# A change to a kernel

A Trainium2 kernel in Tile for eight cores. Each change is traced through the code before it is run; then its result is given, and at the end why.

## The inputs

From the reference program:

~~~python
D_MODEL = 1024
BATCH = 1
SEQ = 1024
DEPTH = 1
GRID_W = 64
N_MEM = 256
BRANCH_W = 256
N_BRANCH = 5
NA_HEADS = 4
NA_HD = 64
NA_KH = 8
NA_KW = 16
DA_HEADS = 4
DA_QK = 32
DA_V = 64
Q_BLOCK = 128
ALIBI_BASE = 8.0
POOL_WINDOWS = (2, 4, 8, 16)
POOL_GROUPS = 4
POOL_GC = 64
SG_CHUNK = 128
SG_GROUPS = 4
SG_GC = 64
MEM_HEADS = 4
MEM_HD = 64
N_SLABS = 15
SLAB_COLS = N_SLABS * BRANCH_W
IN_COLS = SLAB_COLS + N_BRANCH * D_MODEL
EPS = 1e-6
kernel_name = "gated_parallel_hybrid_encoder"
_first_inputs = setup_float32
_narrow_inputs = setup_float32
~~~

The reference program's inputs, by name, type and shape, before any split over the cores:

~~~text
x: bfloat16 [1, 1024, 1024]
mem: bfloat16 [1, 256, 1024]
norm_g: bfloat16 [1, 1024]
w_in: bfloat16 [1, 1024, 8960]
b_gate: bfloat16 [1, 5, 1024]
a_qn_g: bfloat16 [1, 64]
a_kn_g: bfloat16 [1, 64]
a_rpb: bfloat16 [1, 4, 15, 31]
b_qn_g: bfloat16 [1, 32]
b_kn_g: bfloat16 [1, 32]
b_lam_q1: bfloat16 [1, 32]
b_lam_k1: bfloat16 [1, 32]
b_lam_q2: bfloat16 [1, 32]
b_lam_k2: bfloat16 [1, 32]
b_sub_g: bfloat16 [1, 64]
c_w: bfloat16 [1, 4, 64, 64]
c_scale: bfloat16 [1, 256]
d_ln_g: bfloat16 [1, 256]
d_ln_b: bfloat16 [1, 256]
d_ws: bfloat16 [1, 4, 128, 128]
d_bs: bfloat16 [1, 4, 128]
m_norm_g: bfloat16 [1, 1024]
m_wkv: bfloat16 [1, 1024, 512]
m_qn_g: bfloat16 [1, 64]
m_kn_g: bfloat16 [1, 64]
w_branch: bfloat16 [1, 5, 256, 1024]
w_out: bfloat16 [1, 1024, 1024]
~~~

## The kernel

This version passes the check below. Parts that the changes do not touch are left out, as marked.

~~~python
import numpy as np
import concourse.bass as bass
from concourse import mybir
from concourse.libnrt import get_dma_mask_from_physical
from concourse.replica_groups import CoreAddress, logical_to_physical_core_id
BF = mybir.dt.bfloat16
F32 = mybir.dt.float32
FH = mybir.dt.float16
A = mybir.AluOpType
AF = mybir.ActivationFunctionType
X = mybir.AxisListType.X
EPS = 1e-6
NEG = -1e30
PAD = 8
U0 = 896
ALIAS = {"wout": "xt", "MK": "xt", "tg": "wS", "acc": "mt", "wBd": "memT", "pmT": "wkv"}
SIZE = {"xt": 8192, "wS": 6144, "mt": 2048, "memT": 2048, "wkv": 1024}
def input_shard_spec():
    return {}
def _tables():
    mask = np.full((2, 128, 4, 12, 64), NEG, np.float32)
    for half in range(2):
# ... lines 23 to 48 left out
def kernel(tc, ins, outs):
# ... lines 50 to 57 left out
    scratch = nc.dram_tensor("rpb_pad", [24, 160], BF)
    def rv(eng, expr, lo, hi):
        return nc.s_assert_within(eng.snap(expr), lo, hi, skip_runtime_bounds_check_because="partition id is below 8")
    sp, act, pool_e = nc.sync, nc.scalar, nc.gpsimd
    p_sp = sp.partition_id()
# ... lines 63 to 65 left out
    pe_half = rv(nc.tensor, pe_c & 1, 0, 1)
# ... lines 67 to 74 left out
    EN = mybir.EngineType
    with ExitStack() as es:
        es.enter_context(tc.manual_schedule(engines={EN.PE, EN.Activation, EN.DVE, EN.Pool, EN.SP}))
        cp = es.enter_context(tc.sbuf_pool(name="cp", bufs=1))
        wk = es.enter_context(tc.sbuf_pool(name="wk", bufs=2))
        pp = es.enter_context(tc.psum_pool(name="pp", bufs=1))
        def psum(tag, shape, dt=F32, bufs=1):
            return pp.tile(shape, dt, name=tag, tag=tag, bufs=bufs)
        def mm():
            return psum("mm", [128, 512], F32, 2)
        def mmt(dt):
            return psum("mm", [128, 1024], dt, 2)
        def ss():
            return psum("s", [128, 1024], F32, 2)
        def tps():
            return psum("tp", [128, 1024], BF, 1)
        shared = {}
        def const(name, shape, dt):
            tag = ALIAS.get(name, name)
            if tag in SIZE:
                t = shared.setdefault(tag, None) or cp.tile([128, SIZE[tag]], BF, name=tag, tag=tag)
                shared[tag] = t
                n = int(np.prod(shape[1:])) * (2 if dt == F32 else 1)
                f = t[:, 0:n]
                f = f if dt == BF else f.bitcast(dt)
                if len(shape) == 3:
                    f = f.rearrange("p (a b) -> p a b", a=shape[1])
                if len(shape) == 4:
                    f = f.rearrange("p (a b c) -> p a b c", a=shape[1], b=shape[2])
                if len(shape) == 5:
                    f = f.rearrange("p (a b c d) -> p a b c d", a=shape[1], b=shape[2], c=shape[3])
                return f
            return cp.tile(shape, dt, name=name, tag=tag)
# ... lines 108 to 113 left out
        epsc = const("epsc", [128, 1], F32)
# ... lines 115 to 118 left out
        ht = const("ht", [128, 8, 1024 + 2 * PAD], FH)
        NB = const("NB", [128, 4, 12, 64], BF)
        U = const("U", [128, U0 + 1024], F32)
# ... lines 122 to 127 left out
        sp.dma_start(out=xt[:, 0], in_=xv[:, 0])
        act.dma_start(out=gcol[:, 0], in_=ins["norm_g"][0].rearrange("(a p) -> p a", p=128))
        sp.dma_start(out=xt[:, 1], in_=xv[:, 1])
# ... lines 131 to 134 left out
        ident_b, blk_b, blk64_b, flip_b = (mats[:, i, :] for i in range(4))
        ident_ht = const("ident_h", [128, 128], FH)
        ident_h = ident_ht[:]
        wv = w2[:, 0:3840].rearrange("(a p) (s c) -> p a s c", p=128, c=256)
        def col(eng, src, p0, n, j):
            eng.dma_start(out=cols[p0:p0 + n, j:j + 1], in_=src.rearrange("(p o) -> p o", o=1))
        def load_pair(j, s0, step):
            for i in range(2):
                sp.dma_start(out=wS[:, :, j, i], in_=wv[:, :, s0 + step * i, bass.ds(sp_h * 64, 64)])
        def wpair(k, j):
            return wS[:, k, j].rearrange("p a b -> p (a b)")
        load_pair(1, 1, 4)
        load_pair(0, 0, 4)
        sp.dma_start(out=scratch[bass.ds(4 + 4 * sp_half, 15), 48:79], in_=ins["a_rpb"][0][bass.ds(sp_h, 1)].rearrange("o a b -> (o a) b"))
        sp.dma_start(out=slp[:], in_=t_slope[bass.ds(p_sp, 1), 0].partition_broadcast(128))
        load_pair(2, 2, 4)
        pool_e.iota(U[:], pattern=[[-1, U0 + 1024]], base=U0, channel_multiplier=1, allow_small_or_imprecise_dtypes=True)
        pool_e.memset(ht[:, :, 0:PAD], 0.0)
        pool_e.memset(ht[:, :, 1024 + PAD:], 0.0)
        colf = const("colf", [128, 8], F32)
        ssx = const("ssx", [128, 10], F32)
        rx = const("rx", [128, 10], F32)
        gx = const("gx", [128, 8, 128], BF)
        junk = wk.tile([128, 1024], BF, name="junk", tag="junk", bufs=1)
        kT = const("kT", [128, 1024], FH)
        qT = const("qT", [128, 512], FH)
        v = const("v", [128, 8, 128], BF)
        def row_sq(src, j):
            act.activation(junk[:], src, AF.Square, accum_out=ssx[:, j:j + 1])
            nc.vector.tensor_scalar(ssx[:, j:j + 1], ssx[:, j:j + 1], 1.0 / 1024, EPS, A.mult, A.add)
            pool_e.tensor_tensor(rx[:, j:j + 1], ssx[:, j:j + 1], nhalf[:, 0:1], A.pow)
        def row_scale(src, j):
            nc.vector.tensor_scalar(src.bitcast(FH), src, rx[:, j:j + 1], None, A.mult)
        def x_scale(n):
            row_scale(xt[:, n], n)
            tp = mmt(FH) if n % 3 else psum("tp", [128, 1024], FH, 1)
            tp = tp[:].rearrange("p (k q) -> p k q", k=8)
            for k in range(8):
                nc.tensor.transpose(tp[:, k], xt[:, n, 128 * k:128 * k + 128].bitcast(FH), ident_h)
            return tp
        def kproj(t, ks_):
            for k in ks_:
                nc.tensor.matmul(kp[:, 512 * t:512 * t + 512], lhsT=wpair(k, 1), rhs=ht[:, k, PAD + 512 * t:PAD + 512 * t + 512], start=k == 0, stop=k == 7)
        def vproj(t):
            ps = mm()
            for i in range(4):
                for k in range(8):
                    nc.tensor.matmul(ps[:, 128 * i:128 * i + 128], lhsT=ht[:, k, PAD + 128 * (4 * t + i):PAD + 128 * (4 * t + i) + 128], rhs=wpair(k, 2), start=k == 0, stop=k == 7)
            yield
            nc.vector.tensor_copy(v[:, 4 * t:4 * t + 4].rearrange("p a b -> p (a b)"), ps[:])
        def sq_of(ps, n, lo=0, hi=128):
            sq = wk.tile([128, 512], BF, name="sq", tag="sq")
            act.activation(sq[lo:hi, :n], ps, AF.Square)
            return sq
        small = [(ins["a_kn_g"], 0, 64, 1), (ins["b_kn_g"], 64, 32, 1), (ins["b_kn_g"], 96, 32, 1),
                 (ins["a_qn_g"], 0, 64, 0), (ins["b_qn_g"], 64, 32, 0), (ins["b_qn_g"], 96, 32, 0)]
        kp = ss()
        tps_ = {}
        nc.vector.tensor_copy(gx[:], gcol[:, 0].unsqueeze(2).broadcast_to([128, 8, 128]))
        nc.vector.tensor_copy(ident_ht[:], mats[:, 0])
        for n in range(10):
            if n < 8:
# ... lines 197 to 200 left out
                else:
                    for j, nm in enumerate(("b_lam_q1", "b_lam_k1", "b_lam_q2", "b_lam_k2")):
                        if j // 2 == n - 6:
                            pool_e.dma_start(out=lamb[:, j], in_=ins[nm][0].partition_broadcast(128))
            if 1 <= n <= 8:
                tps_[n - 1] = x_scale(n - 1)
            if n >= 2:
                nc.vector.tensor_tensor(ht[:, :, PAD + 128 * n - 256:PAD + 128 * n - 128], tps_[n - 2], gx[:], A.mult)
            if n == 7:
                kproj(0, range(0, 4))
            if n == 8:
                kproj(0, range(4, 8))
        MK = const("MK", [128, 4, 768], BF)
# ... lines 214 to 217 left out
        bgb = const("bgb", [128, 5], BF)
# ... lines 219 to 223 left out
        bgf = const("bgf", [128, 5], F32)
        wBab = const("wBab", [128, 4, 1024], BF)
        wBcm = const("wBcm", [128, 4, 1024], BF)
        xo = const("xo", [128, 2, 512], BF)
# ... lines 228 to 231 left out
        sp.dma_start(out=MK[:], in_=t_mask[bass.ds(sp_half, 1)].rearrange("o p (t f) -> (o p) t f", t=4))
        load_pair(4, 8, 5)
        sp.dma_start(out=gcol[:, 1], in_=ins["m_norm_g"][0].rearrange("(a p) -> p a", p=128))
        sp.dma_start(out=mt[:], in_=ins["mem"][0].rearrange("(a p) d -> p a d", p=128))
# ... lines 236 to 242 left out
        sp.dma_start(out=bgb[:], in_=ins["b_gate"][0].rearrange("i (s n) -> s n i", n=128)[bass.ds(p_sp, 1)].rearrange("o n i -> (o n) i"))
# ... lines 244 to 246 left out
        xov = x2.rearrange("(half pc r j) n -> pc half j r n", half=2, pc=2, r=8)
        GSET = ((2, 4, 3), (0, 1))
        def load_g(i):
            sp.dma_start(out=wG[:, :, i], in_=gv[:, :, i, bass.ds(p_sp * 128, 128)])
        load_g(2)
        sp.dma_start(out=invt[:], in_=t_inv[bass.ds(p_sp, 1)].rearrange("o f -> (o f)").partition_broadcast(64))
        load_g(4)
        sp.dma_start(out=cwb[:], in_=ins["c_w"][0][bass.ds(sp_h, 1)].rearrange("o c e -> (o c) e"))
        sp.dma_start(out=cols[0:64, 5:6], in_=ins["c_scale"][0].rearrange("(h p) -> h p", p=64)[bass.ds(sp_h, 1)].rearrange("o p -> p o"))
# ... lines 256 to 260 left out
        sp.dma_start(out=wsb[:], in_=ins["d_ws"][0].rearrange("g p s -> p g s"))
        sp.dma_start(out=lng[:, 0], in_=ins["d_ln_g"][0].partition_broadcast(128))
        sp.dma_start(out=lng[:, 1], in_=ins["d_ln_b"][0].partition_broadcast(128))
        sp.dma_start(out=bsb[:], in_=ins["d_bs"][0].rearrange("g p -> p g"))
        for tile_, lo, br in ((wBcm, 0, 2), (wBcm, 64, 4), (wBab, 0, 0), (wBab, 64, 1)):
            sp.dma_start(out=tile_[lo:lo + 64], in_=wbv[br].rearrange("(h p) n -> p h n", p=64))
        own = PAD + pe_half * 512
        act.activation(U[:], U[:], AF.Abs, scale=slp[:, 0:1])
        ks = ss()
        def kss(t):
            sq = sq_of(kp[:, 512 * t:512 * t + 512], 512)
            nc.tensor.matmul(ks[:, 512 * t:512 * t + 512], lhsT=blk_b, rhs=sq[:], start=True, stop=True)
        nc.vector.tensor_copy(colf[:, 0:2], cols[:, 0:2])
        nc.vector.tensor_scalar(colf[0:64, 0:1], colf[0:64, 0:1], 0.125, None, A.mult)
        nc.vector.tensor_scalar(colf[64:128, 0:1], colf[64:128, 0:1], 32 ** -0.5, None, A.mult)
        qp = psum("o", [128, 512], F32, 1)
        kproj(1, range(8))
        kss(0)
        for k in range(8):
            nc.tensor.matmul(qp[:], lhsT=wpair(k, 0), rhs=ht[:, k, bass.ds(own, 512)], start=k == 0, stop=k == 7)
        kss(1)
        rk = wk.tile([128, 1024], F32, name="sb", tag="sb")
        rq = wk.tile([128, 1024], F32, name="sb", tag="sb")
        sq = sq_of(qp[:], 512)
        v0 = vproj(0)
        next(v0)
        act.activation(rk[:], ks[:], AF.Ln, bias=epsc[:, 0:1])
        qs = psum("tp", [128, 512], F32, 1)
        nc.tensor.matmul(qs[:], lhsT=blk_b, rhs=sq[:], start=True, stop=True)
        act.activation(rq[:, :512], qs[:], AF.Ln, bias=epsc[:, 0:1])
        act.activation(rk[:], rk[:], AF.Exp, scale=-0.5)
        act.activation(rq[:, :512], rq[:, :512], AF.Exp, scale=-0.5)
        for _ in v0:
            pass
        for t in range(2):
            sl = slice(512 * t, 512 * t + 512)
            nc.vector.scalar_tensor_tensor(kT[:, sl], kp[:, sl], colf[:, 1:2], rk[:, sl], A.mult, A.mult)
        nc.vector.scalar_tensor_tensor(qT[:], qp[:], colf[:, 0:1], rq[:, :512], A.mult, A.mult)
        lm = const("lm", [128, 8], F32)
        lj = const("lj", [128, 32], F32)
        def lam_ops():
            for j in range(2):
                nc.vector.tensor_tensor_reduce(lj[:], lamb[:, 2 * j], lamb[:, 2 * j + 1], 1.0, 0.0, A.mult, A.add, lm[:, j:j + 1])
            act.activation(lm[:, 2:4], lm[:, 0:2], AF.Exp)
            nc.vector.tensor_tensor(lm[:, 4:5], lm[:, 3:4], lm[:, 2:3], A.subtract)
            nc.vector.tensor_scalar(lm[:, 4:5], lm[:, 4:5], 0.2, None, A.subtract)
        yab = [const(f"yab{i}", [128, 256], BF) for i in range(2)]
# ... lines 308 to 318 left out
        cc = es.enter_context(tc.collective(replica_groups=[list(range(8))], shared_outs=dsts, sems=11))
        def a2a(sem, dst, src):
            cc.remote_dma_broadcast_einops(dst, src, remote_sem=cc.sems[sem], rearrange="R p S f -> S p R f")
            cc.wait_inc(cc.sems[sem], 16, acquire=[dst])
        def send(sem, dst, src):
            a2a(sem, dst[:], src[:].rearrange("p (s j) -> p s j", s=8))
        htp = [ht[:, k, PAD:PAD + 1024].rearrange("p (f c q) -> p c f q", f=2, c=2) for k in range(8)]
        gz = {}
        def zgate(pair, name):
            ps = mm()
            for k in range(8):
                nc.tensor.matmul(ps[:], lhsT=wpair(k, pair), rhs=ht[:, k, bass.ds(own, 512)], start=k == 0, stop=k == 7)
            yield
            th = wk.tile([128, 528], F32, name="th", tag="f512", bufs=3)
            act.activation(th[:, :512], ps[:], AF.Tanh, scale=0.5)
            gz[name] = const(name, [128, 512], BF)
            nc.vector.scalar_tensor_tensor(gz[name][:], th[:, :512], 1.0, ps[:], A.add, A.mult)
        def gates(st, pc):
            buf = tg[2 * st + pc].rearrange("p s (i f j) -> p i f s j", f=2, j=32)
            for n, i in enumerate(GSET[st]):
                ps = mm()
                for k in range(8):
                    nc.tensor.matmul(ps[:].rearrange("p (f q) -> p f q", f=2), lhsT=wG[:, k, i], rhs=htp[k][:, pc], start=k == 0, stop=k == 7)
                yield
                act.activation(buf[:, n], ps[:].rearrange("p (f s j) -> p f s j", f=2, s=8), AF.Tanh, bias=bgf[:, i:i + 1], scale=0.5)
            a2a(5 + 2 * st + pc, g_all[2 * st + pc][:], tg[2 * st + pc])
        def gview(i, pc):
            st = 0 if i in GSET[0] else 1
            n = GSET[st].index(i)
            return g_all[2 * st + pc][:, :, 64 * n:64 * n + 64]
        mqT = const("mqT", [128, 512], FH)
        cxs = const("cxs", [64, 528], F32)
        cs = const("cs", [64, 530], F32)
        ones = const("ones", [64, 528], BF)
        memT = const("memT", [128, 8, 256], FH)
        mkT = const("mkT", [128, 256], FH)
        mks_ = const("mks_", [128, 256], F32)
        mv = const("mv", [128, 2, 64], BF)
        side = {}
        def cxmq():
            nc.vector.tensor_copy(gx[:], gcol[:, 1].unsqueeze(2).broadcast_to([128, 8, 128]))
            side["mqs"] = mqs = wk.tile([128, 528], F32, name="mqs", tag="f512", bufs=3)
            for g in range(2):
                ps = mm()
                for k in range(8):
                    nc.tensor.matmul(ps[:, 0:264], lhsT=wpair(k, 4), rhs=ht[:, k, bass.ds(pe_half * 512 + 264 * g, 264)], start=k == 0, stop=k == 7)
                row_sq(mt[:, g], 8 + g)
                yield
                act.activation(cxs[:, 264 * g:264 * g + 264], ps[0:64, 0:264], AF.Copy)
                nc.vector.tensor_copy(mqs[64:128, 264 * g:264 * g + 264], ps[64:128, 0:264])
                row_scale(mt[:, g], 8 + g)
        def memkv():
            nc.vector.tensor_copy(colf[:, 2:5], cols[:, 2:5])
            nc.vector.tensor_scalar(colf[64:128, 2:3], colf[64:128, 2:3], 0.125, None, A.mult)
            nc.vector.tensor_scalar(colf[64:128, 4:5], colf[64:128, 4:5], 0.8, None, A.mult)
            mqs = side["mqs"]
            for i in range(2):
                tp = mmt(FH)[:].rearrange("p (k q) -> p k q", k=8)
                for k in range(8):
                    nc.tensor.transpose(tp[:, k], mt[:, i, 128 * k:128 * k + 128].bitcast(FH), ident_h)
                yield
                nc.vector.tensor_tensor(memT[:, :, 128 * i:128 * i + 128], tp, gx[:], A.mult)
            mkp = mm()
# ... lines 382 to 389 left out
            rq = wk.tile([128, 528], F32, name="rq", tag="f512", bufs=3)
# ... lines 391 to 399 left out
            rk = wk.tile([128, 528], F32, name="rk", tag="f512", bufs=3)
# ... lines 401 to 406 left out
        def mattn():
            pm = wk.tile([128, 1024], BF, name="junk", tag="junk", bufs=1)
# ... lines 409 to 418 left out
            for t in range(4):
                nc.vector.tensor_scalar(pm[:, 256 * t:256 * t + 256], pm[:, 256 * t:256 * t + 256], mst[:, 2, t:t + 1], None, A.mult)
            yield
            pmT = const("pmT", [128, 2, 512], BF)
            tp = mmt(BF)
            tpv = tp[:].rearrange("p (j q) -> p j q", j=2)
            for t in range(4):
                for j in range(2):
# ... lines 427 to 434 left out
            for c in range(2):
                sl = slice(256 * c, 256 * c + 256)
                nc.vector.tensor_tensor(ycm[c][64:128], o[64:128, sl], gz["cm"][64:128, sl], A.mult)
        def cbranch_a():
            nc.vector.tensor_copy(colf[:, 5:6], cols[:, 5:6])
            nc.vector.tensor_scalar(bgf[:], bgb[:], 0.5, None, A.mult)
            nc.vector.tensor_tensor_scan(cs[:, 1:529], ones[:], cxs[:], 0.0, A.mult, A.add)
            dl = wk.tile([64, 512], F32, name="dl", tag="f512", bufs=3)
            nc.vector.tensor_tensor(dl[:], cs[:, bass.ds(dv_w2 + PAD, 512)], cs[:, bass.ds(PAD - dv_w2, 512)], A.subtract)
            pool_e.tensor_tensor(dl[:], dl[:], invt[:], A.mult)
            side["dlb"] = dlb = const("dlb", [64, 512], BF)
            pool_e.tensor_tensor(dlb[:], dl[:], cxs[:, 8:520], A.subtract)
            return iter(())
        def cbranch_b():
            ps = mm()
            nc.tensor.matmul(ps[0:64, :], lhsT=cwb[:], rhs=side["dlb"][:], start=True, stop=True)
            yield
            for c in range(2):
                sl = slice(256 * c, 256 * c + 256)
                nc.vector.scalar_tensor_tensor(ycm[c][0:64], ps[0:64, sl], colf[0:64, 5:6], gz["cm"][0:64, sl], A.mult, A.mult)
            for pc in range(2):
                send(1 + pc, ycm_all[pc], ycm[pc])
        def dbranch():
            wsT = const("wsT", [128, 4, 128], BF)
            tp = mmt(BF)
            for g in range(4):
                nc.tensor.transpose(tp[:, 128 * g:128 * g + 128], wsb[:, g], ident_b)
            uvp = mm()
            for k in range(8):
                nc.tensor.matmul(uvp[:], lhsT=ht[:, k, bass.ds(PAD + pe_c * 128, 128)], rhs=wD[:, k, 0:512], start=k == 0, stop=k == 7)
            yield
            nc.vector.tensor_copy(wsT[:].rearrange("p a b -> p (a b)"), tp[:, 0:512])
            uvz = mm()
            for k in range(8):
                nc.tensor.matmul(uvz[:, 0:256], lhsT=ht[:, k, bass.ds(PAD + pe_c * 128, 128)], rhs=wD[:, k, 512:768], start=k == 0, stop=k == 7)
            duv = const("duv", [128, 512], F32)
            act.activation(duv[:], uvp[:], AF.Gelu_apprx_tanh)
            du, dv = duv[:, 0:256], duv[:, 256:512]
            yield
            dz = const("dz", [128, 256], F32)
            act.activation(dz[:], uvz[:, 0:256], AF.Tanh, scale=0.5)
# ... lines 476 to 497 left out
            yd = const("yd", [128, 256], BF)
            nc.vector.tensor_tensor(yd[:], du, dz[:], A.mult)
            yield
            tp = mmt(BF)
            for j in range(2):
                nc.tensor.transpose(tp[:, 128 * j:128 * j + 128], yd[:, 128 * j:128 * j + 128], ident_b)
            yield
            for rep in range(2):
                nc.vector.tensor_copy(yd8[:, 4 * rep:4 * rep + 4].rearrange("p s (a j) -> p a s j", a=2), tp[:, 0:256].rearrange("p (a s j) -> p a s j", a=2, s=4))
            a2a(0, yd_all[:], yd8[:])
        acc_ = const("acc", [128, 2, 8, 64], F32)
        wBd = const("wBd", [128, 2, 1024], BF)
        wout = const("wout", [128, 8, 1024], BF)
        def nv(t):
            return t[:].rearrange("p (n q) -> p n q", n=8)
        def f512(name):
            return wk.tile([128, 8, 64], F32, name=name, tag="f512", bufs=3)
        def pair_mm(pa, pb, w, yv):
            for n in range(8):
                for h in range(4):
                    for p_, lo in ((pa, 0), (pb, 64)):
                        nc.tensor.matmul(p_[:, 64 * n:64 * n + 64], lhsT=w[lo:lo + 64, h, 128 * n:128 * n + 128], rhs=yv[lo:lo + 64, h], start=h == 0, stop=h == 3)
        def cm_branches(pc):
            acc = acc_[:, pc]
            pc_, pm_ = mm(), mm()
            pair_mm(pc_, pm_, wBcm, ycm_all[pc][:].rearrange("p (h f) j -> p h f j", f=2))
            yield
            nc.vector.scalar_tensor_tensor(acc, gview(2, pc), 1.0, nv(pc_), A.add, A.mult)
            tm = f512("tm")
            nc.vector.scalar_tensor_tensor(tm[:], gview(4, pc), 1.0, nv(pm_), A.add, A.mult)
            pool_e.tensor_tensor(acc, acc, tm[:], A.add)
        def d_branch_mm(pc):
            acc = acc_[:, pc]
            pd_ = mm()
            ydv = yd_all[:].rearrange("p (f c b) (a j) -> p b c f a j", f=2, c=2, a=2)
            for n in range(8):
                for j in range(2):
                    rhs = ydv[:, bass.ds(pe_par, 1), pc, :, j].rearrange("p o f j -> p (o f) j")
                    nc.tensor.matmul(pd_[:, 64 * n:64 * n + 64].rearrange("p (f j) -> p f j", f=2), lhsT=wBd[:, j, 128 * n:128 * n + 128], rhs=rhs, start=j == 0, stop=j == 1)
            yield
            tm = f512("tm")
            nc.vector.scalar_tensor_tensor(tm[:], gview(3, pc), 1.0, nv(pd_), A.add, A.mult)
            pool_e.tensor_tensor(acc, acc, tm[:], A.add)
        mg = [const(f"mg{i}", [128, 8, 64], BF) for i in range(2)]
        def tail(pc):
            pa, pb = mm(), mm()
            pair_mm(pa, pb, wBab, yab_all[pc][:].rearrange("p (h f) j -> p h f j", f=2))
            yield
            t1, t2 = f512("t1"), f512("t2")
            for n in range(0, 8, 4):
                sl = slice(n, n + 4)
                for tt, gi, p_ in ((t1, 0, pa), (t2, 1, pb)):
                    nc.vector.scalar_tensor_tensor(tt[:, sl], gview(gi, pc)[:, sl], 1.0, p_[:, 64 * n:64 * n + 256].rearrange("p (n q) -> p n q", n=4), A.add, A.mult)
                nc.vector.tensor_tensor(t1[:, sl], t1[:, sl], acc_[:, pc, sl], A.add)
                nc.vector.tensor_tensor(mg[pc][:, sl], t1[:, sl], t2[:, sl], A.add)
            yield
            ps = mm()
            for k in range(8):
                for nh in range(2):
                    nc.tensor.matmul(ps[64 * nh:64 * nh + 64, :], lhsT=mg[pc][:, k], rhs=wout[:, k, 512 * nh:512 * nh + 512], start=k == 0, stop=k == 7)
            yield
# ... lines 559 to 573 left out
        SPAN = ((0, 5), (0, 6), (0, 6), (1, 6))
        nst = const("nst", [128, 4, 4], F32)
        dst = const("dst", [128, 4, 16], F32)
        osb = [const(f"osb{t}", [128, 128], BF) for t in range(4)]
        S, P, PT, O = {}, {}, {}, {}
        def p_tile():
            return wk.tile([128, 1024], BF, name="P", tag="P", bufs=4)
        def n_scores(t):
            j0, j1 = SPAN[t]
            n = 128 * (j1 - j0)
            s = S["n", t] = ss()
            nbv = NB[:, t].rearrange("p a b -> p (a b)")
            for a0 in range(0, n, 512):
                a1 = min(n, a0 + 512)
                nc.tensor.matmul(s[:, a0:a1], lhsT=flip_b, rhs=nbv[:, 128 * j0 + a0:128 * j0 + a1], start=True, stop=False)
                if t == 0:
                    nc.tensor.matmul(s[:, a0:a1], lhsT=flip_b, rhs=MK[:, t, 128 * j0 + a0:128 * j0 + a1], start=False, stop=False)
                nc.tensor.matmul(s[:, a0:a1], lhsT=qT[0:64, 128 * t:128 * t + 128], rhs=kT[0:64, bass.ds(pe_half * 256 + 128 * j0 + a0, a1 - a0)], start=False, stop=True)
        def n_soft(t):
            n = 128 * (SPAN[t][1] - SPAN[t][0])
            s = S["n", t]
            nc.vector.tensor_reduce(nst[:, t, 1:2], s[:, :n], X, A.max, negate=True)
            p = P["n", t] = p_tile()
            act.activation(p[:, :n], s[:, :n], AF.Exp, bias=nst[:, t, 1:2], accum_out=nst[:, t, 2:3])
        def n_tr(t):
            n = 128 * (SPAN[t][1] - SPAN[t][0])
            tp = tps()
            for j in range(n // 128):
                nc.tensor.transpose(tp[:, 128 * j:128 * j + 128], P["n", t][:, 128 * j:128 * j + 128], ident_b)
            pT = PT["n", t] = wk.tile([128, 1024], BF, name="pT", tag="pT")
            act.activation(pT[:, :n], tp[:, :n], AF.Copy)
        def n_pv(t):
            j0, j1 = SPAN[t]
            o = psum("o", [128, 64], F32, 1)
            for j in range(j0, j1):
                nc.tensor.matmul(o[:], lhsT=PT["n", t][:, 128 * (j - j0):128 * (j - j0) + 128], rhs=v[:, bass.ds(pe_half * 2 + j, 1), 0:64].rearrange("p o e -> p (o e)"), start=j == j0, stop=j == j1 - 1)
            nc.vector.reciprocal(nst[:, t, 3:4], nst[:, t, 2:3])
            nc.vector.tensor_scalar(osb[t][:, 0:64], o[:], nst[:, t, 3:4], None, A.mult)
        def d_scores(t, m):
            s = S[m, t] = ss()
            lo = 64 + 32 * m
            for a in range(2):
                nc.tensor.matmul(s[:, 512 * a:512 * a + 512], lhsT=qT[lo:lo + 32, 128 * t:128 * t + 128], rhs=kT[lo:lo + 32, 512 * a:512 * a + 512], start=True, stop=True, tile_position=(lo, 0))
        off0 = U0 - dv_half * 512
        def d_soft(t, m):
            st = dst[:, t]
            sb = wk.tile([128, 1024], F32, name="sb", tag="sb")
            nc.vector.tensor_tensor_reduce(sb[:], S[m, t][:], U[:, bass.ds(off0 - 128 * t, 1024)], 1.0, -3e38, A.subtract, A.max, st[:, m:m + 1])
            nc.vector.tensor_scalar(st[:, 2 + m:3 + m], st[:, m:m + 1], -1.0, None, A.mult)
            p = P[m, t] = p_tile()
            act.activation(p[:], sb[:], AF.Exp, bias=st[:, 2 + m:3 + m], accum_out=st[:, 4 + m:5 + m])
        def d_mix(t):
            st = dst[:, t]
            nc.vector.reciprocal(st[:, 6:8], st[:, 4:6])
            nc.vector.scalar_tensor_tensor(st[:, 8:9], st[:, 4:5], lm[:, 4:5], st[:, 7:8], A.mult, A.mult)
            nc.vector.tensor_scalar(P[1, t][:], P[1, t][:], st[:, 8:9], None, A.mult)
            nc.vector.tensor_tensor(P[0, t][:], P[0, t][:], P[1, t][:], A.add)
        def d_tr(t):
            tp = tps()
            for j in range(8):
                nc.tensor.transpose(tp[:, 128 * j:128 * j + 128], P[0, t][:, 128 * j:128 * j + 128], ident_b)
            pT = PT["d", t] = wk.tile([128, 1024], BF, name="pT", tag="pT")
            act.activation(pT[:], tp[:], AF.Copy)
        def d_pv(t):
            st = dst[:, t]
            o = psum("o", [128, 64], F32, 1)
            for j in range(8):
                nc.tensor.matmul(o[:], lhsT=PT["d", t][:, 128 * j:128 * j + 128], rhs=v[:, j, 64:128], start=j == 0, stop=j == 7)
            ob = O[t] = wk.tile([128, 64], F32, name="ob", tag="ob")
            oj = wk.tile([128, 64], F32, name="oj", tag="oj")
            nc.vector.tensor_scalar(ob[:], o[:], st[:, 6:7], None, A.mult)
            nc.vector.tensor_tensor_reduce(oj[:], ob[:], ob[:], 1.0, 0.0, A.mult, A.add, st[:, 9:10])
            nc.vector.tensor_scalar(st[:, 9:10], st[:, 9:10], 1.0 / 64, EPS, A.mult, A.add)
            pool_e.tensor_tensor(st[:, 10:11], st[:, 9:10], nhalf[:, 0:1], A.pow)
        def ab_out(t):
            nc.vector.tensor_scalar(osb[t][:, 64:128], O[t][:], dst[:, t, 10:11], None, A.mult)
            tp = tps()
            nc.tensor.transpose(tp[:, 0:128], osb[t][:], ident_b)
            pc, q = t // 2, t % 2
            nc.vector.scalar_tensor_tensor(yab[pc][:, 128 * q:128 * q + 128], tp[:, 0:128], colf[:, 4:5], gz["ab"][:, 128 * t:128 * t + 128], A.mult, A.mult)
            if q == 1:
                send(3 + pc, yab_all[pc], yab[pc])
        def late_loads():
            sp.dma_start(out=wBd[:], in_=wbv[3].rearrange("(h p) n -> p h n", p=128))
            sp.dma_start(out=wout[:], in_=ins["w_out"][0].rearrange("(a p) n -> p a n", p=128))
            for pc in range(2):
                for nh in range(2):
                    for hf in range(2):
                        src = xov[pc, hf, :, bass.ds(p_sp, 1), 512 * nh:512 * nh + 512].rearrange("j o n -> j (o n)")
                        sp.dma_start(out=xo[64 * nh + 32 * hf:64 * nh + 32 * hf + 32, pc], in_=src)
            return iter(())
        fill = [vproj(1), cxmq(), memkv(), zgate(3, "ab"), zgate(5, "cm"), cbranch_a, late_loads, mattn(), cbranch_b(),
                gates(0, 0), gates(1, 0), gates(0, 1), dbranch(), gates(1, 1), cm_branches(0), d_branch_mm(0), tail(0), cm_branches(1), d_branch_mm(1)]
        def pump(n=1):
            while fill and n:
                g = fill[0]
                if callable(g):
                    g = fill[0] = g()
                try:
                    next(g)
                    n -= 1
                except StopIteration:
                    fill.pop(0)
        n_scores(0)
        d_scores(0, 1)
        pool_e.memset(ones[:], 1.0)
        pool_e.memset(cs[:, 0:1], 0.0)
        pump()
        for t in range(5):
            if t < 4:
                n_soft(t)
                if t == 0:
                    lam_ops()
                    for j in range(1, 4):
                        nbt = NB[:, j].rearrange("p b c -> p (b c)")
                        pool_e.tensor_tensor(nbt, nbt, MK[:, j], A.add)
            if t:
                d_mix(t - 1)
            if 1 < t:
                ab_out(t - 2)
            pump()
            if t < 4:
                d_scores(t, 0)
            if t:
                d_tr(t - 1)
            if t < 4:
                d_soft(t, 1)
            pump()
            if t < 4:
                n_tr(t)
                d_soft(t, 0)
            if t:
                d_pv(t - 1)
            pump()
            if t < 4:
                n_pv(t)
            if t < 3:
                n_scores(t + 1)
                d_scores(t + 1, 1)
            pump()
        ab_out(3)
        pump(100)
        for _ in tail(1):
            pass
~~~

## The check

Each version is built for the chip and then run in the instruction-level simulator with its race detector on. The run must end, and the outputs must be finite and agree with the reference within bounds. A version can fail by a data race, a semaphore race, a deadlock, NaN or inf, wrong values, a read of memory that it has not written, or a refusal by the build. The simulator fills memory that was never written with NaN and refuses most reads of bytes that still belong to an earlier tile. Tile gives a tile its slot at its first write; tiles of one tag take their slots in the order in which the code first writes them, while other ready work may be reordered; a deadlock over slots is found when the kernel is built.

## Change 1, to the kernel above

~~~diff
--- before.py
+++ after.py
@@ -80,10 +80,8 @@
         pp = es.enter_context(tc.psum_pool(name="pp", bufs=1))
         def psum(tag, shape, dt=F32, bufs=1):
             return pp.tile(shape, dt, name=tag, tag=tag, bufs=bufs)
-        def mm():
-            return psum("mm", [128, 512], F32, 2)
-        def mmt(dt):
-            return psum("mm", [128, 1024], dt, 2)
+        def mm(tag="mn", dt=F32):
+            return psum(tag, [128, 512 if dt == F32 else 1024], dt, 1)
         def ss():
             return psum("s", [128, 1024], F32, 2)
         def tps():
@@ -148,6 +146,13 @@
         sp.dma_start(out=scratch[bass.ds(4 + 4 * sp_half, 15), 48:79], in_=ins["a_rpb"][0][bass.ds(sp_h, 1)].rearrange("o a b -> (o a) b"))
         sp.dma_start(out=slp[:], in_=t_slope[bass.ds(p_sp, 1), 0].partition_broadcast(128))
         load_pair(2, 2, 4)
+        ones = const("ones", [64, 528], BF)
+        nc.vector.memset(ones[:], 1.0)
+        wrm = psum("o", [128, 512], F32, 1)
+        def warm(n):
+            for _ in range(n):
+                nc.tensor.matmul(wrm[:], lhsT=ones[:, 0:128], rhs=ones[:, bass.ds(pe_half * 8, 512)], start=True, stop=True)
+        warm(11)
         pool_e.iota(U[:], pattern=[[-1, U0 + 1024]], base=U0, channel_multiplier=1, allow_small_or_imprecise_dtypes=True)
         pool_e.memset(ht[:, :, 0:PAD], 0.0)
         pool_e.memset(ht[:, :, 1024 + PAD:], 0.0)
@@ -167,16 +172,16 @@
             nc.vector.tensor_scalar(src.bitcast(FH), src, rx[:, j:j + 1], None, A.mult)
         def x_scale(n):
             row_scale(xt[:, n], n)
-            tp = mmt(FH) if n % 3 else psum("tp", [128, 1024], FH, 1)
+            tp = mm(("tp", "mm", "mn")[n % 3], FH)
             tp = tp[:].rearrange("p (k q) -> p k q", k=8)
             for k in range(8):
                 nc.tensor.transpose(tp[:, k], xt[:, n, 128 * k:128 * k + 128].bitcast(FH), ident_h)
             return tp
         def kproj(t, ks_):
             for k in ks_:
-                nc.tensor.matmul(kp[:, 512 * t:512 * t + 512], lhsT=wpair(k, 1), rhs=ht[:, k, PAD + 512 * t:PAD + 512 * t + 512], start=k == 0, stop=k == 7)
+                nc.tensor.matmul((kp0, kp1)[t][:], lhsT=wpair(k, 1), rhs=ht[:, k, PAD + 512 * t:PAD + 512 * t + 512], start=k == 0, stop=k == 7)
         def vproj(t):
-            ps = mm()
+            ps = mm(("mm", "mn")[t])
             for i in range(4):
                 for k in range(8):
                     nc.tensor.matmul(ps[:, 128 * i:128 * i + 128], lhsT=ht[:, k, PAD + 128 * (4 * t + i):PAD + 128 * (4 * t + i) + 128], rhs=wpair(k, 2), start=k == 0, stop=k == 7)
@@ -188,7 +193,7 @@
             return sq
         small = [(ins["a_kn_g"], 0, 64, 1), (ins["b_kn_g"], 64, 32, 1), (ins["b_kn_g"], 96, 32, 1),
                  (ins["a_qn_g"], 0, 64, 0), (ins["b_qn_g"], 64, 32, 0), (ins["b_qn_g"], 96, 32, 0)]
-        kp = ss()
+        kp0, kp1 = (psum("s", [128, 512], F32, 2) for _ in range(2))
         tps_ = {}
         nc.vector.tensor_copy(gx[:], gcol[:, 0].unsqueeze(2).broadcast_to([128, 8, 128]))
         nc.vector.tensor_copy(ident_ht[:], mats[:, 0])
@@ -203,6 +208,7 @@
                         if j // 2 == n - 6:
                             pool_e.dma_start(out=lamb[:, j], in_=ins[nm][0].partition_broadcast(128))
             if 1 <= n <= 8:
+                warm(2 if n < 6 else 0)
                 tps_[n - 1] = x_scale(n - 1)
             if n >= 2:
                 nc.vector.tensor_tensor(ht[:, :, PAD + 128 * n - 256:PAD + 128 * n - 128], tps_[n - 2], gx[:], A.mult)
@@ -266,36 +272,29 @@
             sp.dma_start(out=tile_[lo:lo + 64], in_=wbv[br].rearrange("(h p) n -> p h n", p=64))
         own = PAD + pe_half * 512
         act.activation(U[:], U[:], AF.Abs, scale=slp[:, 0:1])
-        ks = ss()
-        def kss(t):
-            sq = sq_of(kp[:, 512 * t:512 * t + 512], 512)
-            nc.tensor.matmul(ks[:, 512 * t:512 * t + 512], lhsT=blk_b, rhs=sq[:], start=True, stop=True)
         nc.vector.tensor_copy(colf[:, 0:2], cols[:, 0:2])
         nc.vector.tensor_scalar(colf[0:64, 0:1], colf[0:64, 0:1], 0.125, None, A.mult)
         nc.vector.tensor_scalar(colf[64:128, 0:1], colf[64:128, 0:1], 32 ** -0.5, None, A.mult)
+        def norm(ps, out, c):
+            sq = sq_of(ps, 512)
+            m = mm("tp")
+            nc.tensor.matmul(m[:], lhsT=blk_b, rhs=sq[:], start=True, stop=True)
+            r = wk.tile([128, 1024], F32, name="sb", tag="sb")
+            act.activation(r[:, :512], m[:], AF.Ln, bias=epsc[:, 0:1])
+            act.activation(r[:, :512], r[:, :512], AF.Exp, scale=-0.5)
+            nc.vector.scalar_tensor_tensor(out, ps, colf[:, c:c + 1], r[:, :512], A.mult, A.mult)
         qp = psum("o", [128, 512], F32, 1)
-        kproj(1, range(8))
-        kss(0)
         for k in range(8):
             nc.tensor.matmul(qp[:], lhsT=wpair(k, 0), rhs=ht[:, k, bass.ds(own, 512)], start=k == 0, stop=k == 7)
-        kss(1)
-        rk = wk.tile([128, 1024], F32, name="sb", tag="sb")
-        rq = wk.tile([128, 1024], F32, name="sb", tag="sb")
-        sq = sq_of(qp[:], 512)
-        v0 = vproj(0)
-        next(v0)
-        act.activation(rk[:], ks[:], AF.Ln, bias=epsc[:, 0:1])
-        qs = psum("tp", [128, 512], F32, 1)
-        nc.tensor.matmul(qs[:], lhsT=blk_b, rhs=sq[:], start=True, stop=True)
-        act.activation(rq[:, :512], qs[:], AF.Ln, bias=epsc[:, 0:1])
-        act.activation(rk[:], rk[:], AF.Exp, scale=-0.5)
-        act.activation(rq[:, :512], rq[:, :512], AF.Exp, scale=-0.5)
-        for _ in v0:
-            pass
-        for t in range(2):
-            sl = slice(512 * t, 512 * t + 512)
-            nc.vector.scalar_tensor_tensor(kT[:, sl], kp[:, sl], colf[:, 1:2], rk[:, sl], A.mult, A.mult)
-        nc.vector.scalar_tensor_tensor(qT[:], qp[:], colf[:, 0:1], rq[:, :512], A.mult, A.mult)
+        norm(kp0[:], kT[:, 0:512], 1)
+        kproj(1, range(8))
+        norm(qp[:], qT[:], 0)
+        vp = [vproj(0), vproj(1)]
+        next(vp[0])
+        norm(kp1[:], kT[:, 512:1024], 1)
+        next(vp[1])
+        for v_ in vp:
+            next(v_, None)
         lm = const("lm", [128, 8], F32)
         lj = const("lj", [128, 32], F32)
         def lam_ops():
@@ -325,7 +324,7 @@
         htp = [ht[:, k, PAD:PAD + 1024].rearrange("p (f c q) -> p c f q", f=2, c=2) for k in range(8)]
         gz = {}
         def zgate(pair, name):
-            ps = mm()
+            ps = mm("mm")
             for k in range(8):
                 nc.tensor.matmul(ps[:], lhsT=wpair(k, pair), rhs=ht[:, k, bass.ds(own, 512)], start=k == 0, stop=k == 7)
             yield
@@ -336,7 +335,7 @@
         def gates(st, pc):
             buf = tg[2 * st + pc].rearrange("p s (i f j) -> p i f s j", f=2, j=32)
             for n, i in enumerate(GSET[st]):
-                ps = mm()
+                ps = mm("mm")
                 for k in range(8):
                     nc.tensor.matmul(ps[:].rearrange("p (f q) -> p f q", f=2), lhsT=wG[:, k, i], rhs=htp[k][:, pc], start=k == 0, stop=k == 7)
                 yield
@@ -349,7 +348,6 @@
         mqT = const("mqT", [128, 512], FH)
         cxs = const("cxs", [64, 528], F32)
         cs = const("cs", [64, 530], F32)
-        ones = const("ones", [64, 528], BF)
         memT = const("memT", [128, 8, 256], FH)
         mkT = const("mkT", [128, 256], FH)
         mks_ = const("mks_", [128, 256], F32)
@@ -373,7 +371,7 @@
             nc.vector.tensor_scalar(colf[64:128, 4:5], colf[64:128, 4:5], 0.8, None, A.mult)
             mqs = side["mqs"]
             for i in range(2):
-                tp = mmt(FH)[:].rearrange("p (k q) -> p k q", k=8)
+                tp = mm(dt=FH)[:].rearrange("p (k q) -> p k q", k=8)
                 for k in range(8):
                     nc.tensor.transpose(tp[:, k], mt[:, i, 128 * k:128 * k + 128].bitcast(FH), ident_h)
                 yield
@@ -420,7 +418,7 @@
                 nc.vector.tensor_scalar(pm[:, 256 * t:256 * t + 256], pm[:, 256 * t:256 * t + 256], mst[:, 2, t:t + 1], None, A.mult)
             yield
             pmT = const("pmT", [128, 2, 512], BF)
-            tp = mmt(BF)
+            tp = mm(dt=BF)
             tpv = tp[:].rearrange("p (j q) -> p j q", j=2)
             for t in range(4):
                 for j in range(2):
@@ -456,19 +454,20 @@
                 send(1 + pc, ycm_all[pc], ycm[pc])
         def dbranch():
             wsT = const("wsT", [128, 4, 128], BF)
-            tp = mmt(BF)
+            tp = mm(dt=BF)
             for g in range(4):
                 nc.tensor.transpose(tp[:, 128 * g:128 * g + 128], wsb[:, g], ident_b)
+            yield
+            nc.vector.tensor_copy(wsT[:].rearrange("p a b -> p (a b)"), tp[:, 0:512])
             uvp = mm()
             for k in range(8):
                 nc.tensor.matmul(uvp[:], lhsT=ht[:, k, bass.ds(PAD + pe_c * 128, 128)], rhs=wD[:, k, 0:512], start=k == 0, stop=k == 7)
             yield
-            nc.vector.tensor_copy(wsT[:].rearrange("p a b -> p (a b)"), tp[:, 0:512])
+            duv = const("duv", [128, 512], F32)
+            act.activation(duv[:], uvp[:], AF.Gelu_apprx_tanh)
             uvz = mm()
             for k in range(8):
                 nc.tensor.matmul(uvz[:, 0:256], lhsT=ht[:, k, bass.ds(PAD + pe_c * 128, 128)], rhs=wD[:, k, 512:768], start=k == 0, stop=k == 7)
-            duv = const("duv", [128, 512], F32)
-            act.activation(duv[:], uvp[:], AF.Gelu_apprx_tanh)
             du, dv = duv[:, 0:256], duv[:, 256:512]
             yield
             dz = const("dz", [128, 256], F32)
@@ -498,7 +497,7 @@
             yd = const("yd", [128, 256], BF)
             nc.vector.tensor_tensor(yd[:], du, dz[:], A.mult)
             yield
-            tp = mmt(BF)
+            tp = mm(dt=BF)
             for j in range(2):
                 nc.tensor.transpose(tp[:, 128 * j:128 * j + 128], yd[:, 128 * j:128 * j + 128], ident_b)
             yield
@@ -509,7 +508,7 @@
         wBd = const("wBd", [128, 2, 1024], BF)
         wout = const("wout", [128, 8, 1024], BF)
         def nv(t):
-            return t[:].rearrange("p (n q) -> p n q", n=8)
+            return t.rearrange("p (n q) -> p n q", n=8)
         def f512(name):
             return wk.tile([128, 8, 64], F32, name=name, tag="f512", bufs=3)
         def pair_mm(pa, pb, w, yv):
@@ -519,7 +518,8 @@
                         nc.tensor.matmul(p_[:, 64 * n:64 * n + 64], lhsT=w[lo:lo + 64, h, 128 * n:128 * n + 128], rhs=yv[lo:lo + 64, h], start=h == 0, stop=h == 3)
         def cm_branches(pc):
             acc = acc_[:, pc]
-            pc_, pm_ = mm(), mm()
+            s_ = ss()
+            pc_, pm_ = s_[:, 0:512], s_[:, 512:1024]
             pair_mm(pc_, pm_, wBcm, ycm_all[pc][:].rearrange("p (h f) j -> p h f j", f=2))
             yield
             nc.vector.scalar_tensor_tensor(acc, gview(2, pc), 1.0, nv(pc_), A.add, A.mult)
@@ -528,7 +528,7 @@
             pool_e.tensor_tensor(acc, acc, tm[:], A.add)
         def d_branch_mm(pc):
             acc = acc_[:, pc]
-            pd_ = mm()
+            pd_ = psum("s", [128, 512], F32, 2)
             ydv = yd_all[:].rearrange("p (f c b) (a j) -> p b c f a j", f=2, c=2, a=2)
             for n in range(8):
                 for j in range(2):
@@ -536,11 +536,12 @@
                     nc.tensor.matmul(pd_[:, 64 * n:64 * n + 64].rearrange("p (f j) -> p f j", f=2), lhsT=wBd[:, j, 128 * n:128 * n + 128], rhs=rhs, start=j == 0, stop=j == 1)
             yield
             tm = f512("tm")
-            nc.vector.scalar_tensor_tensor(tm[:], gview(3, pc), 1.0, nv(pd_), A.add, A.mult)
+            nc.vector.scalar_tensor_tensor(tm[:], gview(3, pc), 1.0, nv(pd_[:]), A.add, A.mult)
             pool_e.tensor_tensor(acc, acc, tm[:], A.add)
         mg = [const(f"mg{i}", [128, 8, 64], BF) for i in range(2)]
         def tail(pc):
-            pa, pb = mm(), mm()
+            s_ = ss()
+            pa, pb = s_[:, 0:512], s_[:, 512:1024]
             pair_mm(pa, pb, wBab, yab_all[pc][:].rearrange("p (h f) j -> p h f j", f=2))
             yield
             t1, t2 = f512("t1"), f512("t2")
@@ -551,7 +552,7 @@
                 nc.vector.tensor_tensor(t1[:, sl], t1[:, sl], acc_[:, pc, sl], A.add)
                 nc.vector.tensor_tensor(mg[pc][:, sl], t1[:, sl], t2[:, sl], A.add)
             yield
-            ps = mm()
+            ps = psum("s", [128, 512], F32, 2)
             for k in range(8):
                 for nh in range(2):
                     nc.tensor.matmul(ps[64 * nh:64 * nh + 64, :], lhsT=mg[pc][:, k], rhs=wout[:, k, 512 * nh:512 * nh + 512], start=k == 0, stop=k == 7)
@@ -604,11 +605,12 @@
             act.activation(pT[:, :n], tp[:, :n], AF.Copy)
         def n_pv(t):
             j0, j1 = SPAN[t]
-            o = psum("o", [128, 64], F32, 1)
+            o = O["p", t][:, 0:64]
             for j in range(j0, j1):
-                nc.tensor.matmul(o[:], lhsT=PT["n", t][:, 128 * (j - j0):128 * (j - j0) + 128], rhs=v[:, bass.ds(pe_half * 2 + j, 1), 0:64].rearrange("p o e -> p (o e)"), start=j == j0, stop=j == j1 - 1)
+                nc.tensor.matmul(o, lhsT=PT["n", t][:, 128 * (j - j0):128 * (j - j0) + 128], rhs=v[:, bass.ds(pe_half * 2 + j, 1), 0:64].rearrange("p o e -> p (o e)"), start=j == j0, stop=j == j1 - 1)
+        def n_out(t):
             nc.vector.reciprocal(nst[:, t, 3:4], nst[:, t, 2:3])
-            nc.vector.tensor_scalar(osb[t][:, 0:64], o[:], nst[:, t, 3:4], None, A.mult)
+            nc.vector.tensor_scalar(osb[t][:, 0:64], O["p", t][:, 0:64], nst[:, t, 3:4], None, A.mult)
         def d_scores(t, m):
             s = S[m, t] = ss()
             lo = 64 + 32 * m
@@ -635,83 +637,106 @@
             pT = PT["d", t] = wk.tile([128, 1024], BF, name="pT", tag="pT")
             act.activation(pT[:], tp[:], AF.Copy)
         def d_pv(t):
+            o = O["p", t + 1][:, 64:128]
+            for j in range(8):
+                nc.tensor.matmul(o, lhsT=PT["d", t][:, 128 * j:128 * j + 128], rhs=v[:, j, 64:128], start=j == 0, stop=j == 7)
+        def d_out(t):
             st = dst[:, t]
-            o = psum("o", [128, 64], F32, 1)
-            for j in range(8):
-                nc.tensor.matmul(o[:], lhsT=PT["d", t][:, 128 * j:128 * j + 128], rhs=v[:, j, 64:128], start=j == 0, stop=j == 7)
             ob = O[t] = wk.tile([128, 64], F32, name="ob", tag="ob")
             oj = wk.tile([128, 64], F32, name="oj", tag="oj")
-            nc.vector.tensor_scalar(ob[:], o[:], st[:, 6:7], None, A.mult)
+            nc.vector.tensor_scalar(ob[:], O["p", t + 1][:, 64:128], st[:, 6:7], None, A.mult)
             nc.vector.tensor_tensor_reduce(oj[:], ob[:], ob[:], 1.0, 0.0, A.mult, A.add, st[:, 9:10])
             nc.vector.tensor_scalar(st[:, 9:10], st[:, 9:10], 1.0 / 64, EPS, A.mult, A.add)
             pool_e.tensor_tensor(st[:, 10:11], st[:, 9:10], nhalf[:, 0:1], A.pow)
+        def ab_tr(t):
+            nc.vector.tensor_scalar(osb[t][:, 64:128], O[t][:], dst[:, t, 10:11], None, A.mult)
+            tp = O["t", t] = tps()
+            nc.tensor.transpose(tp[:, 0:128], osb[t][:], ident_b)
         def ab_out(t):
-            nc.vector.tensor_scalar(osb[t][:, 64:128], O[t][:], dst[:, t, 10:11], None, A.mult)
-            tp = tps()
-            nc.tensor.transpose(tp[:, 0:128], osb[t][:], ident_b)
             pc, q = t // 2, t % 2
-            nc.vector.scalar_tensor_tensor(yab[pc][:, 128 * q:128 * q + 128], tp[:, 0:128], colf[:, 4:5], gz["ab"][:, 128 * t:128 * t + 128], A.mult, A.mult)
+            nc.vector.scalar_tensor_tensor(yab[pc][:, 128 * q:128 * q + 128], O["t", t][:, 0:128], colf[:, 4:5], gz["ab"][:, 128 * t:128 * t + 128], A.mult, A.mult)
             if q == 1:
                 send(3 + pc, yab_all[pc], yab[pc])
-        def late_loads():
+        def load_wBd():
             sp.dma_start(out=wBd[:], in_=wbv[3].rearrange("(h p) n -> p h n", p=128))
-            sp.dma_start(out=wout[:], in_=ins["w_out"][0].rearrange("(a p) n -> p a n", p=128))
-            for pc in range(2):
-                for nh in range(2):
-                    for hf in range(2):
-                        src = xov[pc, hf, :, bass.ds(p_sp, 1), 512 * nh:512 * nh + 512].rearrange("j o n -> j (o n)")
-                        sp.dma_start(out=xo[64 * nh + 32 * hf:64 * nh + 32 * hf + 32, pc], in_=src)
             return iter(())
-        fill = [vproj(1), cxmq(), memkv(), zgate(3, "ab"), zgate(5, "cm"), cbranch_a, late_loads, mattn(), cbranch_b(),
-                gates(0, 0), gates(1, 0), gates(0, 1), dbranch(), gates(1, 1), cm_branches(0), d_branch_mm(0), tail(0), cm_branches(1), d_branch_mm(1)]
-        def pump(n=1):
-            while fill and n:
-                g = fill[0]
-                if callable(g):
-                    g = fill[0] = g()
-                try:
-                    next(g)
-                    n -= 1
-                except StopIteration:
-                    fill.pop(0)
+        streams = {
+            "g": [zgate(3, "ab"), zgate(5, "cm"), gates(0, 0), gates(1, 0), gates(0, 1), gates(1, 1)],
+            "m": [cxmq(), memkv(), load_wBd, cbranch_a, mattn(), cbranch_b()],
+            "d": [dbranch()],
+            "f": [cm_branches(0), d_branch_mm(0), tail(0), cm_branches(1), d_branch_mm(1)],
+        }
+        def pump(names):
+            for c in names:
+                q = streams[c]
+                while q:
+                    if callable(q[0]):
+                        q[0] = q[0]()
+                    if next(q[0], 1) is None:
+                        break
+                    q.pop(0)
         n_scores(0)
         d_scores(0, 1)
-        pool_e.memset(ones[:], 1.0)
         pool_e.memset(cs[:, 0:1], 0.0)
-        pump()
-        for t in range(5):
-            if t < 4:
-                n_soft(t)
-                if t == 0:
-                    lam_ops()
-                    for j in range(1, 4):
-                        nbt = NB[:, j].rearrange("p b c -> p (b c)")
-                        pool_e.tensor_tensor(nbt, nbt, MK[:, j], A.add)
-            if t:
+        PLAN = (("m", "m", ""), ("gm", "gm", "g"), ("gm", "gm", "g"), ("gm", "gm", "g"))
+        for t in range(4):
+            n_soft(t)
+            if t == 0:
+                lam_ops()
+                for j in range(1, 4):
+                    nbt = NB[:, j].rearrange("p b c -> p (b c)")
+                    pool_e.tensor_tensor(nbt, nbt, MK[:, j], A.add)
+                sp.dma_start(out=wout[:], in_=ins["w_out"][0].rearrange("(a p) n -> p a n", p=128))
+                for pc in range(2):
+                    for nh in range(2):
+                        for hf in range(2):
+                            src = xov[pc, hf, :, bass.ds(p_sp, 1), 512 * nh:512 * nh + 512].rearrange("j o n -> j (o n)")
+                            sp.dma_start(out=xo[64 * nh + 32 * hf:64 * nh + 32 * hf + 32, pc], in_=src)
+            else:
                 d_mix(t - 1)
-            if 1 < t:
-                ab_out(t - 2)
-            pump()
-            if t < 4:
-                d_scores(t, 0)
+                n_out(t - 1)
+            if t > 1:
+                d_out(t - 2)
+            pump(PLAN[t][0])
+            d_scores(t, 0)
             if t:
                 d_tr(t - 1)
-            if t < 4:
-                d_soft(t, 1)
-            pump()
-            if t < 4:
-                n_tr(t)
-                d_soft(t, 0)
+            d_soft(t, 1)
+            pump(PLAN[t][1])
+            n_tr(t)
+            if t < 3:
+                n_scores(t + 1)
+            d_soft(t, 0)
+            if t > 1:
+                ab_tr(t - 2)
+            pump(PLAN[t][2])
+            if t > 1:
+                ab_out(t - 2)
+            O["p", t] = psum("o", [128, 128], F32, 1)
             if t:
                 d_pv(t - 1)
-            pump()
-            if t < 4:
-                n_pv(t)
             if t < 3:
-                n_scores(t + 1)
                 d_scores(t + 1, 1)
-            pump()
+            n_pv(t)
+        d_mix(3)
+        n_out(3)
+        d_out(2)
+        pump("g")
+        d_tr(3)
+        pump("m")
+        ab_tr(2)
+        pump("g")
+        ab_out(2)
+        O["p", 4] = psum("o", [128, 128], F32, 1)
+        d_pv(3)
+        d_out(3)
+        pump("gm")
+        ab_tr(3)
+        pump("d")
         ab_out(3)
-        pump(100)
+        for _ in range(20):
+            pump("gmd")
+        for _ in range(20):
+            pump("f")
         for _ in tail(1):
             pass
~~~

### Trace

1. Hunks in order.
- `mm`/`mmt` merge into `mm(tag="mn", dt=F32)` with one buffer per tag: tags mn and mm.
- `ones` and its memset move early, to DVE. `wrm` on tag o and `warm` are new.
- `x_scale` rotates over tp, mm, mn. `kproj` writes `kp0`/`kp1` (tag s). `vproj` uses mm, then mn.
- `warm` calls enter the x loop. `ks`/`kss` and the joint norm become `norm` (tags sq, tp, sb). Both `vproj` run before attention.
- `zgate` and `gates` take mm; memkv, mattn and dbranch take mn. dbranch's yields move.
- `nv` takes an AP. `cm_branches` and `tail` take halves of an s tile; `d_branch_mm` and tail's `ps` take s.
- `n_pv`/`d_pv` share `O["p", t]`; `n_out`, `d_out` and `ab_tr` are split off.
- `late_loads` splits into `load_wBd` and inline `wout`/`xo` loads. The single `fill` list becomes streams g, m, d, f with `PLAN`.

2. PSUM space. mn is 1 bank, mm 1, s 2 x 2 = 4, tp 1, o 1: 8 banks of 2 KiB, exactly full. FH and BF tiles of 1024 elements are 2048 bytes, one bank each. It fits.

3. Warm-up. `lhsT=ones[:, 0:128]` is 64 x 128. The rhs starts at 0 or 8 and ends at 520 at most, inside 528. The DVE memset precedes it in the code. `wrm` is never read, and its last nonempty call is at n=5, before `qp` is first written on o. Closed by `warm(2 if n < 6 else 0)`.

4. `x_scale` rotation. Tile 0 is on tp, 1 on mm, 2 on mn, 3 on tp. Does tile 3 (n=4) meet a reader of tile 0 still to come? That reader, `tps_[n - 2]`, is at n=2. Tile 7 (7 % 3 = 1, tag mm) is written at n=8 and read at n=9, before vproj(0) takes mm. Tile 5 on mn is read at n=7, before vproj(1). Sound.

5. `norm`. `kp0` is complete at n=8. Its m is on tp, after tile 6 is read at n=8. r takes sb slots 0, 1, 0, and the third follows the first's `scalar_tensor_tensor` in DVE order. `colf[:, 0:2]` is written above the calls. Both halves of `v` are copied by `next(v_, None)`. The removed joint Ln/Exp chain is replaced for all three slices: kT 0:512, kT 512:1024 and qT.

6. s tag order: kp0, kp1, n0, d0_1, d0_0, n1, d1_1. d0_0 follows `n_soft(0)`. n1 needs d0_1 released, and `d_soft(0, 1)` is issued before `n_scores(1)`. d1_1 needs d0_0 released, and `d_soft(0, 0)` precedes it. The same holds at t=2, and at t=3 no further scores follow.

7. o tag. At t=1, `d_pv(0)` fills columns 64:128 of `O["p", 1]`, then `n_pv(1)` fills 0:64. Does the second start flag spoil the first group? The Trainium skill's PSUM page states that it clears bits across the bank, not data, and the first group is already complete. Readers `n_out(1)` and `d_out(0)` come at t=2, before `O["p", 2]` is written. At the end `O["p", 4]` holds `d_pv(3)` only, read by `d_out(3)`. Sound.

8. Row tiles in `pair_mm`. Rows 0:64 write `s_[:, 0:512]` and rows 64:128 write `s_[:, 512:1024]`: 2 KiB each, hence different banks. The row-tile collision on one bank does not arise.

9. Aliased `xt`. `wout` covers MK's bytes. MK's readers are n_scores(0) and the three Pool adds; all stand before the moved `sp.dma_start(out=wout[:]...)`, so the write is ordered behind them. wBd over memT: `load_wBd` is called only once memkv is exhausted.

10. Aliased wS/tg. The first tg write is the resume of `gates(0, 0)`. The wS readers are cxmq (pair 4), which ended earlier, and zgate (pairs 3 and 5). Step 11 dates both before that resume.

11. The streams, run by hand. `pump` advances each named stream to its next yield.
- t=0: "m" brings cxmq g=0 to its yield; the second "m" brings g=1 to its yield; then "".
- t=1 first "gm": zgate(ab) yields; cxmq ends and memkv i=0 yields.
- t=1 second "gm": zgate(ab) ends and zgate(cm) yields; memkv consumes i=0, transposes i=1 and yields.
- t=1 third "g": zgate(cm) ends and `gates(0, 0)` issues its matmuls for i=2 and yields.
- t=2 first "gm": g is pumped first. `gates(0, 0)` resumes with `act.activation(buf[:, n], ..., AF.Tanh, bias=bgf[:, i:i + 1], scale=0.5)`. Only then does m resume, inside memkv.

12. The operands of that activation. `ps` is written and tg's bytes are free. Who writes `bgf`? The printed writer is `nc.vector.tensor_scalar(bgf[:], bgb[:], 0.5, None, A.mult)` inside `cbranch_a`. In the earlier code `cbranch_a` stood before every `gates` in `fill`, so list order gave write before read. Now it is in m behind cxmq, memkv and load_wBd, while gates is in g.

13. Could `cbranch_a` have run by then? At the start of t=2, m has had 4 pumps: cxmq's two yields and memkv's two printed yields (i=0, i=1). memkv is still suspended at i=1. Hidden yields in memkv could only delay it more. So `cbranch_a` is not traced when the first gate reads `bgf[:, 2:3]`. The earliest possible place for it is the m half of that same pump, after the g half.

14. Does anything else order or supply it? The constant is declared as `const("bgf", [128, 5], F32)`. It has no alias, so it is its own tile. The DMA fills `bgb`, not `bgf`. Dependencies come from access history in traced order, so the later tensor_scalar becomes a write after the read and cannot serve as its source. Some declaration lines nearby are left out, but the only printed write is in `cbranch_a`, which the diff leaves there. A tile gets its slot at first write, so this read has neither slot nor data behind it. Suspicion confirmed.

15. Remaining places, briefly. `colf[:, 4:5]` is written at memkv's start (t=1), before `ab_out(0)` at t=2. `gz["ab"]` is ready at t=1. `colf[:, 5:6]` is written in `cbranch_a` and read in `cbranch_b`, both in m. tp is free between `ab_tr` and `ab_out`, since g never uses tp. m and d share mn, each with at most one live tile at each printed yield; memkv, mattn and dbranch are partly left out and are not guessed at. The last loops, 20 trips each, exhaust the printed yields.

16. Weighing. PSUM space, rotations, the shared o bank and the aliases hold on the printed lines. The one fault, the `bgf` read ahead of its only printed write, is fixed by trace order and so holds on every schedule and every core. The forecast is a read of never-written memory, at the first Tanh of `gates(0, 0)`. NaN flowing through the bias would be the secondary symptom if the read itself were let through.

Verdict before the run: it reads memory that it has not written, or goes out of bounds (chance of passing: 4 in 100).

### Result

The version read memory that it had not written, or went out of bounds.

~~~text
concourse.bass_interp.WorkerFailure: Worker process crashed during simulation: 1 (exit code 1), 2 (exit code 1), 3 (exit code 1), 4 (exit code 1), 5 (exit code 1), 6 (exit code 1), 7 (exit code 1), 8 (exit code 1)
Worker 1 raised RuntimeError: Attempt to read data for sbuf tensor bgf_326 (id: 39) accessed memory that's uninitialized
(The other workers' errors are in this exception's `raised`, and on stderr.)
~~~

## Trying a fix

Steps 12 to 14 found this fault: worker 1's `bgf_326` is the bias of the first Tanh in `gates(0, 0)`. A repair must trace the 0.5 scaling before that Tanh. The start of `memkv`, pumped at t=1 beside the `colf` scalings, does so without another early wait.

~~~diff
--- before.py
+++ after.py
@@ -368,4 +368,5 @@
         def memkv():
             nc.vector.tensor_copy(colf[:, 2:5], cols[:, 2:5])
+            nc.vector.tensor_scalar(bgf[:], bgb[:], 0.5, None, A.mult)
             nc.vector.tensor_scalar(colf[64:128, 2:3], colf[64:128, 2:3], 0.125, None, A.mult)
             nc.vector.tensor_scalar(colf[64:128, 4:5], colf[64:128, 4:5], 0.8, None, A.mult)
@@ -436,5 +437,4 @@
         def cbranch_a():
             nc.vector.tensor_copy(colf[:, 5:6], cols[:, 5:6])
-            nc.vector.tensor_scalar(bgf[:], bgb[:], 0.5, None, A.mult)
             nc.vector.tensor_tensor_scan(cs[:, 1:529], ones[:], cxs[:], 0.0, A.mult, A.add)
             dl = wk.tile([64, 512], F32, name="dl", tag="f512", bufs=3)
~~~

The first pump of t=1 now writes `bgf`; its first reader resumes at t=2, so every gate depends on a real write. The `bgb` load stands far above, and no tile, bank or semaphore is added. The printed uses of `gz`, `colf` and `dlb` still follow their writes. What remains is a race or wrong value that the early crash hid, likely in the partly left-out `memkv`, `mattn` or `dbranch`. That risk is likely modest, and the build found no slot deadlock. Chance of passing: 85 in 100.

The patched version passed the check.

The run confirms that writing `bgf` in `memkv` ends the uninitialized read; the patched version was not run on a chip. The patch cures the fault and keeps the streams. The try's "without another early wait" is false: DVE must now wait there for the `bgb` load, before `memkv`'s later vector work. The head of `gates(0, 0)` would also do, nearer the reader. The forecast's likely risk rested on left-out lines and did not appear.

## Why change 1 failed

The deciding rule comes from dependency tracking over traced order: a read gets an edge only to earlier writes, so a write traced later is ordered after it and cannot feed it. Before the change the single list `fill` held `cbranch_a` ahead of every `gates`, and list order protected the read.

On a chip the first Tanh would take whatever bytes lay in that tile as bias and give wrong gates, so the code itself implies harm (not run).

The trace in hindsight. The forecast was right, by the true cause. Steps 11 to 13 decided it: the pump counts, three for g and four for m before t=2, recount correctly.

Step 5 says "the third follows the first's `scalar_tensor_tensor` in DVE order". The third `r` is first written by `act.activation` on ScalarE, so it is the wait for the sb slot that orders it.

Step 6 says "at t=3 no further scores follow". `d_scores(3, 0)` is issued at t=3; what stops is `n_scores(t + 1)` and `d_scores(t + 1, 1)`.

Step 10 lists only `cxmq` and `zgate` as readers of wS. `kproj`, `vproj` and the `qp` matmuls read it too, through `wpair` with pairs 1, 2 and 0; all of them are traced before attention, so its conclusion stands.

Step 14 says the read "has neither slot nor data behind it". The message names an sbuf tensor and complains of uninitialized memory: what it shows missing is the data.

Step 15 rests tp on "since g never uses tp". That does not cover the last pair: between `ab_tr(3)` and `ab_out(3)` it is stream d that is pumped. The printed PSUM tiles of `dbranch` are on mn, but part of `dbranch` is left out.

The result settles the doubt about left-out lines: no hidden write filled `bgf` in time. Steps 13 and 15 leaned on partly unseen `memkv`, `mattn` and `dbranch`, and said so. The patched version passed, so no second fault stood behind the first under this check.

To carry over. When one ordered work list is split into streams that are pumped separately, list each tile that an item in one stream writes and an item in another reads, and count pumps to see that the write is traced before the first read.
